# A change to a kernel

A Trainium2 kernel in raw Bass for eight cores. Each change is traced through the code before it is run; then its result is given, and at the end why.

## The inputs

From the reference program:

~~~python
D_MODEL = 1024
BATCH = 2
SEQ = 8192
DEPTH = 1
PLE_DIM = 256
HEAD_DIM = 64
N_ATTN_HEADS = 8
D_ATTN = N_ATTN_HEADS * HEAD_DIM
D_CONV = D_MODEL // 2
D_MIX = D_ATTN + D_CONV
D_IN = 3 * D_ATTN + 2 * D_CONV
CONV_WIDTH = 31
ROPE_DIM = HEAD_DIM // 4
ROPE_THETA = 500000.0
DILATED_PATTERNS = ((128, 1), (512, 4), (2048, 16))
ATTN_BLOCK = 128
N_KEYS = 128
N_EXPERTS = N_KEYS * N_KEYS
PEER_HEADS = 8
PEER_TOPK = 16
D_KEY = 256
PEER_BLOCK = 128
EPS = 1e-6
def setup_inputs(seed: int = 0) -> dict:
    key = jax.random.key(seed)
    ks = jax.random.split(key, 20)
    nrm = lambda k, shape, scale: jax.random.normal(k, shape, jnp.float32) * scale
    gain = lambda k, shape: 1.0 + 0.02 * jax.random.normal(k, shape, jnp.float32)
    return {
        "x": nrm(ks[0], (BATCH, SEQ, D_MODEL), 1.0),
        "p": nrm(ks[1], (DEPTH, BATCH, SEQ, PLE_DIM), 1.0),
        "positions": jnp.broadcast_to(jnp.arange(SEQ, dtype=jnp.int32), (BATCH, SEQ)),
        "norm_mix": gain(ks[2], (DEPTH, D_MODEL)),
        "w_in": nrm(ks[3], (DEPTH, D_MODEL, D_IN), D_MODEL ** -0.5),
        "conv_w": nrm(ks[4], (DEPTH, CONV_WIDTH, D_CONV), CONV_WIDTH ** -0.5),
        "conv_b": nrm(ks[5], (DEPTH, D_CONV), 0.02),
        "conv_ln_g": gain(ks[6], (DEPTH, D_CONV)),
        "conv_ln_b": nrm(ks[7], (DEPTH, D_CONV), 0.02),
        "g_attn_out": gain(ks[8], (DEPTH, D_ATTN)),
        "g_conv_out": gain(ks[9], (DEPTH, D_CONV)),
        "w_out": nrm(ks[10], (DEPTH, D_MIX, D_MODEL), D_MIX ** -0.5),
        "norm_ffn": gain(ks[11], (DEPTH, D_MODEL)),
        "peer_wq": nrm(ks[12], (DEPTH, D_MODEL, PEER_HEADS * D_KEY), D_MODEL ** -0.5),
        "sub_keys": nrm(ks[13], (DEPTH, 2, N_KEYS, D_KEY // 2), (D_KEY // 2) ** -0.5),
        "expert_u": nrm(ks[14], (DEPTH, N_EXPERTS, D_MODEL), D_MODEL ** -0.5),
        "expert_v": nrm(ks[15], (DEPTH, N_EXPERTS, D_MODEL), PEER_HEADS ** -0.5),
        "norm_ple": gain(ks[16], (DEPTH, D_MODEL)),
        "w_ple_gate": nrm(ks[17], (DEPTH, D_MODEL, D_MODEL), D_MODEL ** -0.5),
        "w_ple_proj": nrm(ks[18], (DEPTH, PLE_DIM, D_MODEL), PLE_DIM ** -0.5),
        "final_norm": gain(ks[19], (D_MODEL,)),
    }
~~~

## The kernel

This version passes the check below. Parts that the changes do not touch are left out, as marked.

~~~python
import contextlib
import numpy as np
import concourse.bass as bass
import concourse.mybir as mybir
from concourse.bass_utils import run_bass_kernel_spmd
F32 = mybir.dt.float32
BF16 = mybir.dt.bfloat16
I32 = mybir.dt.int32
U32 = mybir.dt.uint32
AF = mybir.ActivationFunctionType
ALU = mybir.AluOpType
AX = mybir.AxisListType
NCORES = 8
D = 1024
TOK = 2048
HALO = 2048
NT = TOK // 128
NTH = (TOK + HALO) // 128
EPS = 1e-6
PATTERNS = ((128, 1), (512, 4), (2048, 16))
TWO_PI = 6.283185307179586
C1 = 6.28125
C2 = TWO_PI - C1
NB, NDG = 12, 8
def bc(ap, shape):
    return ap.to_broadcast(list(shape))
def build_program():
    nc = bass.Bass("TRN2", target_bir_lowering=False)
    def dt_in(name, shape, dt=F32):
        return nc.dram_tensor(name, list(shape), dt, kind="ExternalInput").ap()
    T = {}
    T["xh"] = dt_in("xh", [NTH * 128, D])
    T["pos_tm"] = dt_in("pos_tm", [128, NTH], I32)
    T["hv"] = dt_in("hv", [128, 1])
    T["invf"] = dt_in("invf", [128, 8])
    T["ident"] = dt_in("ident", [128, 128])
    T["w_in"] = dt_in("w_in", [D, 2560])
    T["g_mix"] = dt_in("g_mix", [128, 8])
    T["mask2"] = dt_in("mask2", [128, 2, 128])
    T["cw"] = dt_in("cw", [128, 4, 31])
    T["convb"] = dt_in("convb_r", [128, 512])
    T["lng"] = dt_in("lng_r", [128, 512])
    T["lnb"] = dt_in("lnb_r", [128, 512])
    T["g_y"] = dt_in("g_y", [128, 8])
    T["w_out"] = dt_in("w_out", [D, D])
    T["out"] = nc.dram_tensor("out", [TOK, D], F32, kind="ExternalOutput").ap()
    T["od"] = nc.dram_tensor("od", [3, TOK, 520], F32, kind="Internal").ap()
    T["h1d"] = nc.dram_tensor("h1d", [TOK, D], F32, kind="Internal").ap()
    T["p_own"] = dt_in("p_own", [TOK, 256])
    T["w_pq"] = dt_in("w_pq", [D, 2048])
    T["skT"] = dt_in("skT", [128, 2, 128])
    T["w_g"] = dt_in("w_g", [D, D])
    T["w_p"] = dt_in("w_p", [256, D])
    T["g_ffn"] = dt_in("g_ffn_r", [128, D])
    T["g_ple"] = dt_in("g_ple", [128, 8])
    T["fn"] = dt_in("fn_r", [128, D])
    T["iota"] = dt_in("iota16", [128, 16])
    T["euv"] = dt_in("euv", [16384, 2 * D])
    T["euvb"] = nc.dram_tensor("euvb", [16384, 2 * D], BF16, kind="Internal").ap()
    T["vd"] = nc.dram_tensor("vd", [NTH * 128, 520], BF16, kind="Internal").ap()
    with contextlib.ExitStack() as outer:
        T["ident_f"] = outer.enter_context(nc.sbuf_tensor("ident_f", [128, 128], F32))
        T["ident_b"] = outer.enter_context(nc.sbuf_tensor("ident_b", [128, 128], BF16))
        T["hv_sb"] = outer.enter_context(nc.sbuf_tensor("hv_sb", [128, 1], F32))
        T["s_ecast"] = outer.enter_context(nc.semaphore("s_ecast"))
        with contextlib.ExitStack() as mid:
            T["qT"] = mid.enter_context(nc.sbuf_tensor("qT", [128, 2, 4, TOK], BF16))
            T["kT"] = mid.enter_context(nc.sbuf_tensor("kT", [128, 4, NTH * 128], BF16))
            T["gluT"] = mid.enter_context(nc.sbuf_tensor("gluT", [128, 4, 128 + TOK], BF16))
            phase_project(nc, T)
            phase_attend(nc, T)
            phase_mix(nc, T)
        phase_peer(nc, T)
    return nc
def phase_project(nc, T):
    with contextlib.ExitStack() as st:
        def sb(name, shape, dt=F32):
            return st.enter_context(nc.sbuf_tensor(name, list(shape), dt))
        def ps(name, shape, dt=F32):
            return st.enter_context(nc.psum_tensor(name, list(shape), dt))
        sems = []
        def sem(name):
            sems.append(st.enter_context(nc.semaphore("A_" + name)))
            return sems[-1]
        qT, kT, gluT = T["qT"], T["kT"], T["gluT"]
        ident_f, ident_b, hv = T["ident_f"], T["ident_b"], T["hv_sb"]
        xh, vd, w_in = T["xh"], T["vd"], T["w_in"]
        W = sb("W_in_bf", [128, 8, 2560], BF16)
        gmix = sb("gmix", [128, 8])
        pos_i = sb("pos_i", [128, NTH], I32)
        pos_f = sb("pos_f", [128, NTH])
        invf = sb("invf_sb", [128, 8])
        ang = sb("ang", [128, NTH, 8])
        sinT = sb("sinT", [128, NTH, 8])
        cosT = sb("cosT", [128, NTH, 8])
        tmpa = [sb(f"tmpa{i}", [128, NTH, 8]) for i in range(2)]
        tmpn = sb("tmpn", [128, NTH, 8])
        tmpi = sb("tmpi", [128, NTH, 8], I32)
        xt = [sb(f"xt{i}", [128, D]) for i in range(2)]
        junk = sb("junk", [128, D], BF16)
        ss = [sb(f"ss{i}", [128, 1]) for i in range(2)]
        rt = [sb(f"rt{i}", [128, 1]) for i in range(2)]
        rstd = [sb(f"rstd{i}", [128, 1]) for i in range(2)]
        xs = [sb(f"xs{i}", [128, D], BF16) for i in range(2)]
        xnT = [sb(f"xnT{i}", [128, 8, 128], BF16) for i in range(2)]
        zc = sb("zc", [128, 1024])
        zb = sb("zb", [128, 1024], BF16)
        rtmp = [sb(f"rtmp{i}", [128, 16, 8]) for i in range(4)]
        vt = [sb(f"vt{i}", [128, 8, 65], BF16) for i in range(2)]
        sg = sb("sg", [128, 512])
        glu = sb("glu", [128, 512], BF16)
        pst = [ps(f"pst{i}", [128, 8, 128], BF16) for i in range(2)]
        ps_qk = ps("ps_qk", [128, 1024])
        ps_v = ps("ps_v", [128, 512])
        ps_ag = ps("ps_ag", [128, 1024])
        pst2 = ps("pst2", [128, 8, 128], BF16)
        s_const, s_qzero, s_w, s_identb = sem("const"), sem("qzero"), sem("w"), sem("identb")
        s_trig, s_sin = sem("trig"), sem("sin")
        s_xt, s_vd = [sem("xt0"), sem("xt1")], [sem("vd0"), sem("vd1")]
        s_sq, s_rt, s_rstd, s_xs, s_xst, s_xnT = sem("sq"), sem("rt"), sem("rstd"), sem("xs"), sem("xst"), sem("xnT")
        s_qk, s_v, s_ag = sem("qk"), sem("v"), sem("ag")
        s_zc, s_vcopy, s_vone, s_vown, s_sg, s_glu = sem("zc"), sem("vcopy"), sem("vone"), sem("vown"), sem("sg"), sem("glu")
        s_rope, s_zcast, s_zb, s_zt, s_gt = sem("rope"), sem("zcast"), sem("zb"), sem("zt"), sem("gt")
        s_q, s_k, s_gluT = sem("q"), sem("k"), sem("gluT")
        FIRST_CONV = NT - 1
        def conv_no(i):
            return i - FIRST_CONV
        with nc.Block() as block:
            @block.sync
            def _(sp):
                sp.dma_start(out=ident_f[:], in_=T["ident"][:, :]).then_inc(s_const, 16)
                sp.dma_start(out=hv[:], in_=T["hv"][:, :]).then_inc(s_const, 16)
                sp.dma_start(out=gmix[:], in_=T["g_mix"][:, :]).then_inc(s_const, 16)
                sp.dma_start(out=pos_i[:], in_=T["pos_tm"][:, :]).then_inc(s_const, 16)
                sp.dma_start(out=invf[:], in_=T["invf"][:, :]).then_inc(s_const, 16)
                def load_x(i):
                    if i >= 2:
                        sp.wait_ge(s_sq, i - 1)
                        sp.wait_ge(s_xs, i - 1)
                    sp.dma_start(out=xt[i % 2][:], in_=xh[i * 128:(i + 1) * 128, :]).then_inc(s_xt[i % 2], 16)
                load_x(0)
                for i in range(NTH):
                    if i + 1 < NTH:
                        load_x(i + 1)
                    sp.wait_ge(s_vcopy, i + 1)
                    if i < NT:
                        sp.wait_ge(s_vone, i + 1)
                    else:
                        sp.wait_ge(s_vown, i - NT + 1)
                    sp.dma_start(out=vd[i * 128:(i + 1) * 128, :], in_=vt[i % 2][:].rearrange("p h e -> p (h e)")).then_inc(s_vd[i % 2], 16)
                sp.wait_ge(s_vd[0], 16 * (NTH // 2))
                sp.wait_ge(s_vd[1], 16 * (NTH // 2))
            @block.gpsimd
            def _(pool):
                pool.memset(qT[:, 0, :, :], 0.0).then_inc(s_qzero, 1)
                pool.memset(qT[:, 1, :, :], 0.0).then_inc(s_qzero, 1)
                for c in range(8):
                    for hh in range(2):
                        pool.dma_start(out=W[:, c, hh * 1280:(hh + 1) * 1280],
                                       in_=w_in[c * 128:(c + 1) * 128, hh * 1280:(hh + 1) * 1280]).then_inc(s_w, 16)
                pool.wait_ge(s_sin, 2)
                for i in range(NTH):
                    own = i >= NT
                    lo, nh = (0, 16) if own else (512, 8)
                    if own:
                        if i >= 2:
                            pool.wait_ge(s_vd[i % 2], 16 * (i // 2))
                        pool.memset(vt[i % 2][:, :, 64:65], 1.0).then_inc(s_vown, 1)
                    zv = zc[:, lo:1024].rearrange("p (h e) -> p h e", e=64)
                    cs = bc(cosT[:, i, :].unsqueeze(1), [128, nh, 8])
                    sn = bc(sinT[:, i, :].unsqueeze(1), [128, nh, 8])
                    z1, z2 = zv[:, :, 0:8], zv[:, :, 8:16]
                    pool.wait_ge(s_zc, i + 1)
                    if i:
                        pool.wait_ge(s_zb, 2 * i)
                    pool.tensor_tensor(out=rtmp[0][:, 0:nh, :], in0=z1, in1=cs, op=ALU.mult).then_inc(s_rope, 1)
                    pool.tensor_tensor(out=rtmp[1][:, 0:nh, :], in0=z2, in1=sn, op=ALU.mult).then_inc(s_rope, 1)
                    pool.tensor_tensor(out=rtmp[2][:, 0:nh, :], in0=z2, in1=cs, op=ALU.mult).then_inc(s_rope, 1)
                    pool.tensor_tensor(out=rtmp[3][:, 0:nh, :], in0=z1, in1=sn, op=ALU.mult).then_inc(s_rope, 1)
            @block.vector
            def _(dve):
                dve.wait_ge(s_const, 80)
                dve.tensor_copy(out=ident_b[:], in_=ident_f[:]).then_inc(s_identb, 1)
                dve.tensor_copy(out=pos_f[:], in_=pos_i[:]).then_inc(s_trig, 1)
                dve.wait_ge(s_trig, 1)
                dve.tensor_tensor(out=ang[:], in0=bc(pos_f[:].unsqueeze(2), [128, NTH, 8]),
                                  in1=bc(invf[:].unsqueeze(1), [128, NTH, 8]), op=ALU.mult).then_inc(s_trig, 1)
                for n, shift in enumerate((0.0, np.pi / 2)):
                    a, t0 = tmpa[n], 2 + 10 * n
                    dve.wait_ge(s_trig, t0)
                    dve.tensor_scalar(out=a[:], in0=ang[:], scalar1=float(shift), scalar2=None, op0=ALU.add).then_inc(s_trig, 1)
                    dve.wait_ge(s_trig, t0 + 1)
                    dve.tensor_scalar(out=tmpn[:], in0=a[:], scalar1=1.0 / TWO_PI, scalar2=0.5, op0=ALU.mult, op1=ALU.add).then_inc(s_trig, 1)
                    dve.wait_ge(s_trig, t0 + 2)
                    dve.tensor_copy(out=tmpi[:], in_=tmpn[:]).then_inc(s_trig, 1)
                    dve.wait_ge(s_trig, t0 + 3)
                    dve.tensor_copy(out=tmpn[:], in_=tmpi[:]).then_inc(s_trig, 1)
                    dve.wait_ge(s_trig, t0 + 4)
                    dve.scalar_tensor_tensor(out=a[:], in0=tmpn[:], scalar=-C1, in1=a[:], op0=ALU.mult, op1=ALU.add).then_inc(s_trig, 1)
                    dve.wait_ge(s_trig, t0 + 5)
                    dve.scalar_tensor_tensor(out=a[:], in0=tmpn[:], scalar=-C2, in1=a[:], op0=ALU.mult, op1=ALU.add).then_inc(s_trig, 1)
                    dve.wait_ge(s_trig, t0 + 6)
                    dve.tensor_scalar(out=tmpn[:], in0=a[:], scalar1=-np.pi, scalar2=TWO_PI, op0=ALU.is_lt, op1=ALU.mult).then_inc(s_trig, 1)
                    dve.wait_ge(s_trig, t0 + 7)
                    dve.tensor_tensor(out=a[:], in0=a[:], in1=tmpn[:], op=ALU.add).then_inc(s_trig, 1)
                    dve.wait_ge(s_trig, t0 + 8)
                    dve.tensor_scalar(out=tmpn[:], in0=a[:], scalar1=np.pi, scalar2=-TWO_PI, op0=ALU.is_gt, op1=ALU.mult).then_inc(s_trig, 1)
                    dve.wait_ge(s_trig, t0 + 9)
                    dve.tensor_tensor(out=a[:], in0=a[:], in1=tmpn[:], op=ALU.add).then_inc(s_trig, 1)
                for n in range(2):
                    dve.wait_ge(s_trig, 22 + n)
                    dve.tensor_scalar(out=tmpa[n][:], in0=tmpa[n][:], scalar1=-3.14159, scalar2=3.14159, op0=ALU.max, op1=ALU.min).then_inc(s_trig, 1)
                def norm(i):
                    b = i % 2
                    dve.wait_ge(s_rt, i + 1)
                    dve.reciprocal(out=rstd[b][:], in_=rt[b][:]).then_inc(s_rstd, 1)
                    dve.wait_ge(s_xt[b], 16 * (i // 2 + 1))
                    dve.wait_ge(s_rstd, i + 1)
                    if i >= 2:
                        dve.wait_ge(s_xst, i - 1)
                    dve.tensor_scalar(out=xs[b][:], in0=xt[b][:], scalar1=rstd[b][:, 0:1], scalar2=None, op0=ALU.mult).then_inc(s_xs, 1)
                    dve.wait_ge(s_xst, i + 1)
                    if i >= 2:
                        dve.wait_ge(s_v, i - 1)
                        if i - 2 >= FIRST_CONV:
                            dve.wait_ge(s_ag, conv_no(i - 2) + 1)
                    dve.tensor_tensor(out=xnT[b][:], in0=pst[b][:], in1=bc(gmix[:].unsqueeze(2), [128, 8, 128]), op=ALU.mult).then_inc(s_xnT, 1)
                norm(0)
                for i in range(NTH):
                    own = i >= NT
                    lo, nh = (0, 16) if own else (512, 8)
                    if i + 1 < NTH:
                        norm(i + 1)
                    if not own:
                        if i >= 2:
                            dve.wait_ge(s_vd[i % 2], 16 * (i // 2))
                        dve.tensor_copy(out=vt[i % 2][:, :, 64:65], in_=bc(hv[:].unsqueeze(1), [128, 8, 1])).then_inc(s_vone, 1)
                    if i >= FIRST_CONV:
                        j = conv_no(i)
# ... lines 240 to 255 left out
                    dve.tensor_copy(out=kT[:, :, i * 128:(i + 1) * 128], in_=pst2[:, 4:8, :]).then_inc(s_k, 1)
            @block.scalar
            def _(act):
                for n, dst in enumerate((sinT, cosT)):
                    act.wait_ge(s_trig, 23 + n)
                    act.activation(out=dst[:], in_=tmpa[n][:], func=AF.Sin).then_inc(s_sin, 1)
                def square(i):
                    b = i % 2
                    act.wait_ge(s_xt[b], 16 * (i // 2 + 1))
                    act.activation(out=junk[:], in_=xt[b][:], func=AF.Square, accum_out=ss[b][:]).then_inc(s_sq, 1)
                    act.wait_ge(s_sq, i + 1)
                    if i >= 2:
                        act.wait_ge(s_rstd, i - 1)
                    act.activation(out=rt[b][:], in_=ss[b][:], func=AF.Sqrt, scale=1.0 / D, bias=EPS).then_inc(s_rt, 1)
                square(0)
                for i in range(NTH):
                    own = i >= NT
                    lo = 0 if own else 512
                    vb = i % 2
                    if i + 1 < NTH:
                        square(i + 1)
                    act.wait_ge(s_qk, i + 1)
                    if i:
                        act.wait_ge(s_zcast, i)
                        act.wait_ge(s_rope, 4 * i)
                    act.copy(out=zc[:, lo:1024], in_=ps_qk[:, lo:1024]).then_inc(s_zc, 1)
                    pv3 = ps_v[:, :].rearrange("p (h e) -> p h e", e=64)
                    act.wait_ge(s_v, i + 1)
                    if i >= 2:
                        act.wait_ge(s_vd[vb], 16 * (i // 2))
                    if own:
                        act.activation(out=vt[vb][:, :, 0:64], in_=pv3, func=AF.Copy).then_inc(s_vcopy, 1)
                    else:
                        act.wait_ge(s_const, 80)
                        act.activation(out=vt[vb][:, :, 0:64], in_=pv3, func=AF.Copy, scale=hv[:, 0:1]).then_inc(s_vcopy, 1)
                    if i >= FIRST_CONV:
                        j = conv_no(i)
                        act.wait_ge(s_ag, j + 1)
                        if j:
                            act.wait_ge(s_glu, j)
                        act.activation(out=sg[:], in_=ps_ag[:, 512:1024], func=AF.Sigmoid).then_inc(s_sg, 1)
                    if own:
                        o = i - NT
                        act.wait_ge(s_zt, i + 1)
                        act.wait_ge(s_qzero, 2)
                        act.activation(out=qT[0:64, 0, :, o * 128:(o + 1) * 128], in_=pst2[0:64, 0:4, :], func=AF.Copy).then_inc(s_q, 1)
                        act.activation(out=qT[64:128, 1, :, o * 128:(o + 1) * 128], in_=pst2[64:128, 0:4, :], func=AF.Copy).then_inc(s_q, 1)
                    if i >= FIRST_CONV:
                        j = conv_no(i)
                        act.wait_ge(s_gt, j + 1)
                        act.copy(out=gluT[:, :, j * 128:(j + 1) * 128], in_=pst2[:, 0:4, :]).then_inc(s_gluT, 1)
            @block.tensor
            def _(pe):
                pe.wait_ge(s_identb, 1)
                def transpose_x(i):
                    b = i % 2
                    pe.wait_ge(s_xs, i + 1)
                    if i >= 2:
                        pe.wait_ge(s_xnT, i - 1)
                    for c in range(7):
                        pe.transpose(out=pst[b][:, c, :], in_=xs[b][:, c * 128:(c + 1) * 128], identity=ident_b[:])
                    pe.transpose(out=pst[b][:, 7, :], in_=xs[b][:, 896:1024], identity=ident_b[:]).then_inc(s_xst, 1)
                def slab(i, out, col0):
                    for c in range(8):
                        mm = pe.matmul(out, lhsT=xnT[i % 2][:, c, :], rhs=W[:, c, col0:col0 + 512], start=(c == 0), stop=(c == 7))
                    return mm
                transpose_x(0)
                for i in range(NTH):
                    own = i >= NT
                    if i + 1 < NTH:
                        transpose_x(i + 1)
                    if i == 0:
                        pe.wait_ge(s_w, 256)
                    pe.wait_ge(s_xnT, i + 1)
                    if i:
                        pe.wait_ge(s_zc, i)
                    if own:
                        slab(i, ps_qk[:, 0:512], 0)
                    slab(i, ps_qk[:, 512:1024], 512).then_inc(s_qk, 1)
                    if i:
                        pe.wait_ge(s_vcopy, i)
                    slab(i, ps_v[:, :], 1024).then_inc(s_v, 1)
                    if i >= FIRST_CONV:
                        j = conv_no(i)
                        if j:
                            pe.wait_ge(s_glu, j)
                        slab(i, ps_ag[:, 0:512], 1536)
                        slab(i, ps_ag[:, 512:1024], 2048).then_inc(s_ag, 1)
                    pe.wait_ge(s_zb, 2 * (i + 1))
                    if i:
                        pe.wait_ge(s_k, i)
                        if i - 1 >= FIRST_CONV:
                            pe.wait_ge(s_gluT, conv_no(i - 1) + 1)
                    for c in range(0 if own else 4, 8):
                        mm = pe.transpose(out=pst2[:, c, :], in_=zb[:, c * 128:(c + 1) * 128], identity=ident_b[:])
                    mm.then_inc(s_zt, 1)
                    if i >= FIRST_CONV:
                        j = conv_no(i)
                        pe.wait_ge(s_glu, j + 1)
                        pe.wait_ge(s_k, i + 1)
                        for c in range(4):
                            mm = pe.transpose(out=pst2[:, c, :], in_=glu[:, c * 128:(c + 1) * 128], identity=ident_b[:])
                        mm.then_inc(s_gt, 1)
        nc.clear_and_free_semaphores(sems)
        nc.all_engine_barrier()
def phase_attend(nc, T):
    with contextlib.ExitStack() as st:
        def sb(name, shape, dt=F32):
            return st.enter_context(nc.sbuf_tensor(name, list(shape), dt))
        def ps(name, shape, dt=F32):
            return st.enter_context(nc.psum_tensor(name, list(shape), dt))
        sems = []
        def sem(name):
            sems.append(st.enter_context(nc.semaphore("B_" + name)))
            return sems[-1]
        qT, kT, vd, od = T["qT"], T["kT"], T["vd"], T["od"]
        vp = sb("vp", [128, 32, 520], BF16)
        mask_f = sb("mask_f", [128, 2, 128])
        mask_b = sb("mask_b", [128, 2, 128], BF16)
        e_sb = [sb(f"e_sb{i}", [128, 4, 2, 128], BF16) for i in range(2)]
        pT = [sb(f"pT{i}", [128, 4, 2, 128], BF16) for i in range(2)]
        o_sb = [sb(f"o_sb{i}", [128, 520]) for i in range(2)]
        ps_s = [ps(f"ps_s{i}", [128, 4, 2, 128]) for i in range(2)]
        ps_o = [ps(f"ps_o{i}", [128, 4, 65]) for i in range(2)]
        s_mask, s_maskb, s_vp = sem("mask"), sem("maskb"), sem("vp")
        s_s, s_e, s_p, s_o, s_ocopy = sem("s"), sem("e"), sem("p"), sem("o"), sem("ocopy")
        s_od = [sem("od0"), sem("od1")]
        blocks = [(pi, d, r, nbq) for pi, (_, d) in enumerate(PATTERNS) for r in range(d) for nbq in range(16 // d, 32 // d)]
        NBLK = len(blocks)
        vp_loads = [4, 8, 24]
        with nc.Block() as block:
            @block.sync
            def _(sp):
                sp.dma_start(out=mask_f[:], in_=T["mask2"][:, :, :]).then_inc(s_mask, 16)
                for pi, (_, d) in enumerate(PATTERNS):
                    vsrc = vd.rearrange("(nbk jk d) f -> jk d nbk f", jk=128, d=d)
                    vpv = vp[:].rearrange("p (r nbk) f -> p r nbk f", r=d)
                    odv = od[pi].rearrange("(nb i d) f -> i d nb f", i=128, d=d)
                    if pi:
                        sp.wait_ge(s_o, 2 * 16 * pi)
                    if d == 1:
                        for g in range(4):
                            sp.dma_start(out=vpv[:, 0, g * 8:(g + 1) * 8, :], in_=vsrc[:, 0, g * 8:(g + 1) * 8, :]).then_inc(s_vp, 16)
                    else:
                        for r in range(d):
                            sp.dma_start(out=vpv[:, r, :, :], in_=vsrc[:, r, :, :]).then_inc(s_vp, 16)
                    for k in range(16 * pi, 16 * pi + 16):
                        _, _, r, nbq = blocks[k]
                        sp.wait_ge(s_ocopy, 2 * (k + 1))
                        sp.dma_start(out=odv[:, r, nbq - 16 // d, :], in_=o_sb[k % 2][:]).then_inc(s_od[k % 2], 16)
                sp.wait_ge(s_od[0], 16 * (NBLK // 2))
                sp.wait_ge(s_od[1], 16 * (NBLK // 2))
            @block.gpsimd
            def _(pool):
                for r in range(16):
                    if r:
                        pool.wait_ge(T["s_ecast"], 16 * r)
                    pool.dma_start(out=T["euvb"][r * 1024:(r + 1) * 1024, :], in_=T["euv"][r * 1024:(r + 1) * 1024, :]).then_inc(T["s_ecast"], 16)
                pool.wait_ge(T["s_ecast"], 256)
            @block.vector
            def _(dve):
                dve.wait_ge(s_mask, 16)
                dve.tensor_copy(out=mask_b[:], in_=mask_f[:]).then_inc(s_maskb, 1)
                dve.wait_ge(s_maskb, 1)
                for k in range(NBLK):
                    for half in range(2):
                        dve.wait_ge(s_e, 2 * k + half + 1)
                        if k:
                            dve.wait_ge(s_o, 2 * (k - 1) + half + 1)
                        dve.tensor_tensor(out=pT[half][:], in0=e_sb[half][:], in1=bc(mask_b[:].unsqueeze(1), [128, 4, 2, 128]),
                                          op=ALU.mult).then_inc(s_p, 1)
            @block.scalar
            def _(act):
                for k in range(NBLK):
                    for half in range(2):
                        act.wait_ge(s_s, 2 * k + half + 1)
                        if k:
                            act.wait_ge(s_p, 2 * (k - 1) + half + 1)
                        act.activation(out=e_sb[half][:], in_=ps_s[half][:], func=AF.Exp, scale=0.125).then_inc(s_e, 1)
                    for half in range(2):
                        act.wait_ge(s_o, 2 * k + half + 1)
                        if k >= 2:
                            act.wait_ge(s_od[k % 2], 16 * (k // 2))
                        act.activation(out=o_sb[k % 2][:, half * 260:(half + 1) * 260], in_=ps_o[half][:].rearrange("p h e -> p (h e)"),
                                       func=AF.Copy).then_inc(s_ocopy, 1)
            @block.tensor
            def _(pe):
                n_vp = 0
                for k, (pi, d, r, nbq) in enumerate(blocks):
                    vpv = vp[:].rearrange("p (r nbk) f -> p r nbk f", r=d)
                    qs = (nbq - 16 // d) * 128 * d + r
                    for half in range(2):
                        if k:
                            pe.wait_ge(s_e, 2 * (k - 1) + half + 1)
                        for hh in range(4):
                            h = half * 4 + hh
                            for kb in range(2):
                                ks = (nbq - 1 + kb) * 128 * d + r
                                mm = pe.matmul(ps_s[half][:, hh, kb, :], lhsT=kT[:, h // 2, ks:ks + 127 * d + 1:d],
                                               rhs=qT[:, h % 2, h // 2, qs:qs + 127 * d + 1:d], start=True, stop=True)
                        mm.then_inc(s_s, 1)
                    if k % 16 == 0:
                        n_vp += (4, 4, 16)[pi]
                        pe.wait_ge(s_vp, 16 * n_vp)
                    for half in range(2):
                        pe.wait_ge(s_p, 2 * k + half + 1)
                        if k:
                            pe.wait_ge(s_ocopy, 2 * (k - 1) + half + 1)
                        for hh in range(4):
                            h = half * 4 + hh
                            for kb in range(2):
                                mm = pe.matmul(ps_o[half][:, hh, :], lhsT=pT[half][:, hh, kb, :], rhs=vpv[:, r, nbq - 1 + kb, h * 65:(h + 1) * 65],
                                               start=(kb == 0), stop=(kb == 1))
                        mm.then_inc(s_o, 1)
        nc.clear_and_free_semaphores(sems)
        nc.all_engine_barrier()
def phase_mix(nc, T):
    with contextlib.ExitStack() as st:
        def sb(name, shape, dt=F32):
            return st.enter_context(nc.sbuf_tensor(name, list(shape), dt))
        def ps(name, shape, dt=F32):
            return st.enter_context(nc.psum_tensor(name, list(shape), dt))
        sems = []
        def sem(name):
            sems.append(st.enter_context(nc.semaphore("C_" + name)))
            return sems[-1]
        gluT, ident_f, ident_b, xh, od, h1d = T["gluT"], T["ident_f"], T["ident_b"], T["xh"], T["od"], T["h1d"]
        Wo = sb("Wo", [128, 8, D], BF16)
        gy = sb("gy", [128, 8])
        cw = sb("cw_sb", [128, 4, 31])
        diagW = sb("diagW", [128, 4, 31, 128], BF16)
        convb = sb("convb", [128, 512])
        lng = sb("lng", [128, 512])
        lnb = sb("lnb", [128, 512])
        o3 = [sb(f"o3_{i}", [128, 3, 520]) for i in range(2)]
# ... lines 491 to 513 left out
        s_yt, s_yT, s_h, s_h1 = sem("yt"), sem("yT"), sem("h"), sem("h1")
        with nc.Block() as block:
            @block.sync
            def _(sp):
                sp.dma_start(out=gy[:], in_=T["g_y"][:, :]).then_inc(s_const, 16)
                sp.dma_start(out=cw[:], in_=T["cw"][:, :, :]).then_inc(s_const, 16)
                sp.dma_start(out=convb[:], in_=T["convb"][:, :]).then_inc(s_const, 16)
                sp.dma_start(out=lng[:], in_=T["lng"][:, :]).then_inc(s_const, 16)
                sp.dma_start(out=lnb[:], in_=T["lnb"][:, :]).then_inc(s_const, 16)
                def load(t):
                    b = t % 2
                    if t >= 2:
                        sp.wait_ge(s_acc, 2 * (t - 1))
                    sp.dma_start(out=o3[b][:], in_=od[:, t * 128:(t + 1) * 128, :].rearrange("a p f -> p a f")).then_inc(s_o3[b], 16)
                    if t >= 2:
                        sp.wait_ge(s_h1, t - 1)
                    sp.dma_start(out=xr[b][:], in_=xh[HALO + t * 128:HALO + (t + 1) * 128, :]).then_inc(s_xr[b], 16)
                load(0)
                for t in range(NT):
                    if t + 1 < NT:
                        load(t + 1)
                    sp.wait_ge(s_h1, t + 1)
                    sp.dma_start(out=h1d[t * 128:(t + 1) * 128, :], in_=h1[t % 2][:]).then_inc(s_h1d[t % 2], 16)
                sp.wait_ge(s_h1d[0], 16 * (NT // 2))
                sp.wait_ge(s_h1d[1], 16 * (NT // 2))
            @block.gpsimd
            def _(pool):
                for c in range(8):
                    pool.dma_start(out=Wo[:, c, :], in_=T["w_out"][c * 128:(c + 1) * 128, :]).then_inc(s_wo, 16)
                pool.wait_ge(s_const, 80)
                for cc in range(4):
                    for j in range(1, 31, 2):
                        pool.tensor_scalar(out=diagW[:, cc, j, :], in0=ident_f[:], scalar1=cw[:, cc, j:j + 1], scalar2=None,
                                           op0=ALU.mult).then_inc(s_diag[1], 1)
                for t in range(NT):
                    pool.wait_ge(s_ln, t + 1)
                    pool.tensor_tensor(out=cs2[:], in0=cs2[:], in1=lng[:], op=ALU.mult).then_inc(s_lng, 1)
                    pool.wait_ge(s_lng, t + 1)
                    pool.tensor_tensor(out=cs2[:], in0=cs2[:], in1=lnb[:], op=ALU.add).then_inc(s_lnb, 1)
            @block.vector
            def _(dve):
                dve.wait_ge(s_const, 80)
                for cc in range(4):
                    for j in range(0, 31, 2):
                        dve.tensor_scalar(out=diagW[:, cc, j, :], in0=ident_f[:], scalar1=cw[:, cc, j:j + 1], scalar2=None,
                                          op0=ALU.mult).then_inc(s_diag[0], 1)
                accf = acc[:].rearrange("p h e -> p (h e)")
                attf = attn[:].rearrange("p h e -> p (h e)")
                for t in range(NT):
                    b = t % 2
                    dve.wait_ge(s_o3[b], 16 * (t // 2 + 1))
                    if t:
                        dve.wait_ge(s_attn, t)
                    dve.tensor_tensor(out=accf, in0=o3[b][:, 0, :], in1=o3[b][:, 1, :], op=ALU.add).then_inc(s_acc, 1)
                    dve.wait_ge(s_acc, 2 * t + 1)
                    dve.tensor_tensor(out=accf, in0=accf, in1=o3[b][:, 2, :], op=ALU.add).then_inc(s_acc, 1)
                    dve.wait_ge(s_acc, 2 * t + 2)
                    dve.reciprocal(out=rden[:], in_=acc[:, :, 64]).then_inc(s_rden, 1)
                    dve.wait_ge(s_rden, t + 1)
                    if t:
                        dve.wait_ge(s_ya, t)
                    dve.tensor_tensor(out=attn[:], in0=acc[:, :, 0:64], in1=bc(rden[:].unsqueeze(2), [128, 8, 64]), op=ALU.mult).then_inc(s_attn, 1)
                    dve.wait_ge(s_art, t + 1)
                    dve.reciprocal(out=sm[2][:], in_=sm[1][:]).then_inc(s_arc, 1)
                    dve.wait_ge(s_arc, t + 1)
                    if t:
                        dve.wait_ge(s_yt, t)
                    dve.tensor_scalar(out=yb[:, 0:512], in0=attf, scalar1=sm[2][:, 0:1], scalar2=None, op0=ALU.mult).then_inc(s_ya, 1)
                    dve.wait_ge(s_conv, t + 1)
                    if t:
                        dve.wait_ge(s_yc, t)
                    dve.tensor_tensor(out=cs[:], in0=ps_c[b][:], in1=convb[:], op=ALU.add).then_inc(s_cs, 1)
                    dve.wait_ge(s_cs, t + 1)
                    dve.bn_stats(out=bst[:], in_=cs[:]).then_inc(s_bst, 1)
                    dve.wait_ge(s_bst, t + 1)
                    dve.bn_aggr(out=mv[:], in_=bst[:]).then_inc(s_mv, 1)
                    dve.wait_ge(s_lrt, t + 1)
                    dve.reciprocal(out=sm[7][:], in_=sm[6][:]).then_inc(s_lrc, 1)
                    dve.wait_ge(s_lrc, t + 1)
                    dve.tensor_scalar(out=cs2[:], in0=cs[:], scalar1=mv[:, 0:1], scalar2=sm[7][:, 0:1], op0=ALU.subtract, op1=ALU.mult).then_inc(s_ln, 1)
                    dve.wait_ge(s_crt, t + 1)
                    dve.reciprocal(out=sm[5][:], in_=sm[4][:]).then_inc(s_crc, 1)
                    dve.wait_ge(s_crc, t + 1)
                    dve.tensor_scalar(out=yb[:, 512:1024], in0=cs[:], scalar1=sm[5][:, 0:1], scalar2=None, op0=ALU.mult).then_inc(s_yc, 1)
                    dve.wait_ge(s_yt, t + 1)
                    if t:
                        dve.wait_ge(s_h, t)
                    dve.tensor_tensor(out=yT[:], in0=ps_t[:], in1=bc(gy[:].unsqueeze(2), [128, 8, 128]), op=ALU.mult).then_inc(s_yT, 1)
                    dve.wait_ge(s_h, t + 1)
                    dve.wait_ge(s_xr[b], 16 * (t // 2 + 1))
                    if t >= 2:
                        dve.wait_ge(s_h1d[b], 16 * (t // 2))
                    dve.tensor_tensor(out=h1[b][:], in0=ps_h[:], in1=xr[b][:], op=ALU.add).then_inc(s_h1, 1)
            @block.scalar
            def _(act):
                attf = attn[:].rearrange("p h e -> p (h e)")
                for t in range(NT):
                    act.wait_ge(s_attn, t + 1)
                    act.activation(out=junk2[:], in_=attf, func=AF.Square, accum_out=sm[0][:]).then_inc(s_asq, 1)
                    act.wait_ge(s_asq, t + 1)
                    act.activation(out=sm[1][:], in_=sm[0][:], func=AF.Sqrt, scale=1.0 / 512, bias=EPS).then_inc(s_art, 1)
                    act.wait_ge(s_mv, t + 1)
                    act.activation(out=sm[6][:], in_=mv[:, 1:2], func=AF.Sqrt, scale=1.0, bias=EPS).then_inc(s_lrt, 1)
                    act.wait_ge(s_lnb, t + 1)
                    act.activation(out=cs[:], in_=cs2[:], func=AF.Silu).then_inc(s_silu, 1)
                    act.wait_ge(s_silu, t + 1)
                    act.activation(out=junk2[:], in_=cs[:], func=AF.Square, accum_out=sm[3][:]).then_inc(s_csq, 1)
                    act.wait_ge(s_csq, t + 1)
                    act.activation(out=sm[4][:], in_=sm[3][:], func=AF.Sqrt, scale=1.0 / 512, bias=EPS).then_inc(s_crt, 1)
            @block.tensor
            def _(pe):
                def conv(t):
                    b = t % 2
                    if t >= 2:
                        pe.wait_ge(s_cs, t - 1)
                    for cc in range(4):
                        if t == 0:
                            pe.wait_ge(s_diag[0], 16 * (cc + 1))
                            pe.wait_ge(s_diag[1], 15 * (cc + 1))
                        for j in range(31):
                            col = 128 + t * 128 - 30 + j
                            mm = pe.matmul(ps_c[b][:, cc * 128:(cc + 1) * 128], lhsT=gluT[:, cc, col:col + 128], rhs=diagW[:, cc, j, :],
                                           start=(j == 0), stop=(j == 30))
                    mm.then_inc(s_conv, 1)
                conv(0)
                for t in range(NT):
                    if t + 1 < NT:
                        conv(t + 1)
                    pe.wait_ge(s_ya, t + 1)
                    pe.wait_ge(s_yc, t + 1)
                    if t:
                        pe.wait_ge(s_yT, t)
                    for c in range(8):
                        mm = pe.transpose(out=ps_t[:, c, :], in_=yb[:, c * 128:(c + 1) * 128], identity=ident_b[:])
                    mm.then_inc(s_yt, 1)
                    if t == 0:
                        pe.wait_ge(s_wo, 128)
                    pe.wait_ge(s_yT, t + 1)
                    if t:
                        pe.wait_ge(s_h1, t)
                    for hf in range(2):
                        for c in range(8):
                            mm = pe.matmul(ps_h[:, hf * 512:(hf + 1) * 512], lhsT=yT[:, c, :], rhs=Wo[:, c, hf * 512:(hf + 1) * 512],
                                           start=(c == 0), stop=(c == 7))
                    mm.then_inc(s_h, 1)
        nc.clear_and_free_semaphores(sems)
        nc.all_engine_barrier()
def phase_peer(nc, T):
    with contextlib.ExitStack() as st:
        def sb(name, shape, dt=F32):
            return st.enter_context(nc.sbuf_tensor(name, list(shape), dt))
        def ps(name, shape, dt=F32):
            return st.enter_context(nc.psum_tensor(name, list(shape), dt))
        sems = []
        def sem(name):
            sems.append(st.enter_context(nc.semaphore("D_" + name)))
            return sems[-1]
        ident_f, ident_b, h1d, euvb = T["ident_f"], T["ident_b"], T["h1d"], T["euvb"]
        Wq = sb("Wq", [128, 8, 2048], BF16)
        Wg = sb("Wg", [128, 8, D], BF16)
# ... lines 674 to 708 left out
        actg = sb("actg", [128, 128])
        sm = [sb(f"dsm{i}", [128, 1]) for i in range(9)]
        junk = sb("junkd", [128, D], BF16)
        uvb = [sb(f"uvb{i}", [128, 2 * D], BF16) for i in range(NB)]
        dg = [sb(f"dg{i}", [128, 128], BF16) for i in range(NDG)]
        h2 = sb("h2", [128, D])
        xn3b = sb("xn3b", [128, D], BF16)
        xn3T = sb("xn3T", [128, 8, 128], BF16)
        sgm = sb("sgm", [128, D])
        pt = [sb(f"pt{i}", [128, 256]) for i in range(3)]
        ptb = sb("ptb", [128, 256], BF16)
        pTT = sb("pTT", [128, 2, 128], BF16)
        ps_t = ps("psd_t", [128, 8, 128], BF16)
        ps_tb = ps("psd_tb", [128, 8, 128], BF16)
        ps_pq = ps("ps_pq", [128, 4, 128])
        ps_sc = ps("ps_sc", [128, 4, 128])
        ps_y = ps("ps_y", [128, D])
        ps_g = ps("ps_g", [128, D])
        s_const, s_sk, s_wq, s_wg, s_wp = sem("const"), sem("sk"), sem("wq"), sem("wg"), sem("wp")
        s_h1t, s_pt, s_out = [sem("h1t0"), sem("h1t1")], [sem("pt0"), sem("pt1"), sem("pt2")], sem("out")
        s_uv = [sem(f"uv{i}") for i in range(NB)]
        s_fsq, s_frt, s_frc, s_xn2, s_xn2b, s_ft, s_xn2T = (sem("fsq"), sem("frt"), sem("frc"), sem("xn2"), sem("xn2b"), sem("ft"),
                                                            sem("xn2T"))
        s_pq, s_pqT, s_sc, s_ssb = sem("pq"), sem("pqT"), sem("sc"), sem("ssb")
        s_top, s_eidx, s_esub, s_exp, s_gate = sem("top"), sem("eidx"), sem("esub"), sem("exp"), sem("gate")
        s_dot, s_gelu, s_actg, s_dg, s_y, s_h2 = sem("dot"), sem("gelu"), sem("actg"), sem("dg"), sem("y"), sem("h2")
        s_bsq, s_brt, s_brc, s_xn3b, s_bt, s_xn3T = sem("bsq"), sem("brt"), sem("brc"), sem("xn3b"), sem("bt"), sem("xn3T")
        s_g, s_sgm, s_ptb, s_ptt, s_pTT, s_p, s_gp, s_h3 = (sem("g"), sem("sgm"), sem("ptb"), sem("ptt"), sem("pTT"), sem("p"),
                                                            sem("gp"), sem("h3"))
        s_osq, s_ort, s_orc, s_outt = sem("osq"), sem("ort"), sem("orc"), sem("outt")
        def pq_step(g, q):
            return 5 + 6 * g + q
        def half_step(hp):
            return 30 + 2 * hp
        def cand_step(h):
            return 64 + 3 * h
        PER_TILE = 16 * 5 + 2 + 8 * 5 + 4 + 6 + 1
        def run(parts, k):
            for p in parts:
                while p[1] is not None and p[1] <= k:
                    p[1] = next(p[0], None)
        def started(gen):
            return [gen, next(gen, None)]
        with nc.Block() as block:
            @block.sync
            def _(sp):
                sp.dma_start(out=skf[:], in_=T["skT"][:, :, :]).then_inc(s_const, 16)
                sp.dma_start(out=gffn[:], in_=T["g_ffn"][:, :]).then_inc(s_const, 16)
                sp.dma_start(out=fnr[:], in_=T["fn"][:, :]).then_inc(s_const, 16)
                sp.dma_start(out=gple[:], in_=T["g_ple"][:, :]).then_inc(s_const, 16)
                sp.dma_start(out=iota[:], in_=T["iota"][:, :]).then_inc(s_const, 16)
                def load(t):
                    if t >= 2:
                        sp.wait_ge(s_h2, t - 1)
                    sp.dma_start(out=h1t[t % 2][:], in_=h1d[t * 128:(t + 1) * 128, :]).then_inc(s_h1t[t % 2], 16)
                    if t >= 3:
                        sp.wait_ge(s_ptb, t - 2)
                    sp.dma_start(out=pt[t % 3][:], in_=T["p_own"][t * 128:(t + 1) * 128, :]).then_inc(s_pt[t % 3], 16)
                load(0)
                for t in range(NT):
                    if t + 1 < NT:
                        load(t + 1)
                    if t:
                        sp.wait_ge(s_outt, t)
                        sp.dma_start(out=T["out"][(t - 1) * 128:t * 128, :], in_=outt[:]).then_inc(s_out, 16)
                sp.wait_ge(s_outt, NT)
                sp.dma_start(out=T["out"][(NT - 1) * 128:NT * 128, :], in_=outt[:]).then_inc(s_out, 16)
                sp.wait_ge(s_out, 16 * NT)
            @block.gpsimd
            def _(pool):
                for c in range(8):
                    pool.dma_start(out=Wq[:, c, :], in_=T["w_pq"][c * 128:(c + 1) * 128, :]).then_inc(s_wq, 16)
                for c in range(8):
                    pool.dma_start(out=Wg[:, c, :], in_=T["w_g"][c * 128:(c + 1) * 128, :]).then_inc(s_wg, 16)
                for c in range(2):
                    pool.dma_start(out=Wp[:, c, :], in_=T["w_p"][c * 128:(c + 1) * 128, :]).then_inc(s_wp, 16)
                for t in range(NT):
                    pool.wait_ge(s_eidx, t + 1)
                    for k in range(128):
                        n = t * 128 + k
                        b = n % NB
                        if n >= NB:
                            pool.wait_ge(s_y, n - NB + 1)
                        pool.indirect_dma_start(out=uvb[b][:], out_offset=None, in_=euvb[:, :],
                                                in_offset=bass.IndirectOffsetOnAxis(ap=eidx[t % 2][:, k:k + 1], axis=0)).then_inc(s_uv[b], 16)
            @block.vector
            def _(dve):
                def top16(src, scr, vout, iout, at):
                    dve.max(out=vout[:, 0:8], in_=src).then_inc(s_top, 1)
                    dve.wait_ge(s_top, at + 1)
                    dve.max_index(out=iout[:, 0:8], in_max=vout[:, 0:8], in_values=src).then_inc(s_top, 1)
                    dve.match_replace(out=scr, in_to_replace=vout[:, 0:8], in_values=src, imm_value=-1e30).then_inc(s_top, 1)
                    dve.wait_ge(s_top, at + 3)
                    dve.max(out=vout[:, 8:16], in_=scr).then_inc(s_top, 1)
                    dve.wait_ge(s_top, at + 4)
                    dve.max_index(out=iout[:, 8:16], in_max=vout[:, 8:16], in_values=scr).then_inc(s_top, 1)
                def front(t):
                    s = t % 2
                    at = t * PER_TILE
                    yield 0
                    dve.wait_ge(s_frt, t + 1)
                    dve.reciprocal(out=sm[2][:], in_=sm[1][:]).then_inc(s_frc, 1)
                    dve.wait_ge(s_frc, t + 1)
                    dve.wait_ge(s_h1t[s], 16 * (t // 2 + 1))
                    if t:
                        dve.wait_ge(s_xn2b, t)
                    dve.scalar_tensor_tensor(out=xn2[:], in0=h1t[s][:], scalar=sm[2][:, 0:1], in1=gffn[:], op0=ALU.mult, op1=ALU.mult).then_inc(s_xn2, 1)
                    for hp in range(16):
                        yield half_step(hp)
                        if hp % 4 == 0:
                            dve.wait_ge(s_ssb, 4 * t + hp // 4 + 1)
                        top16(s_sb[:, hp * 128:(hp + 1) * 128], s2[:, hp * 128:(hp + 1) * 128], v16[:, hp, :], i16[:, hp, :], at + 5 * hp)
                    at += 80
                    yield 62
                    v16v = v16[:].rearrange("p (h two) k -> p h two k", two=2)
                    i16v = i16f[:].rearrange("p (h two) k -> p h two k", two=2)
                    dve.wait_ge(s_top, at)
                    dve.tensor_copy(out=i16f[:], in_=i16[:]).then_inc(s_top, 1)
                    dve.tensor_tensor(out=cand[:], in0=bc(v16v[:, :, 0, :].unsqueeze(3), [128, 8, 16, 16]),
                                      in1=bc(v16v[:, :, 1, :].unsqueeze(2), [128, 8, 16, 16]), op=ALU.add).then_inc(s_top, 1)
                    at += 2
                    dve.wait_ge(s_top, at)
                    for h in range(8):
                        yield cand_step(h)
                        top16(cand[:, h, :, :].rearrange("p a b -> p (a b)"), s2[:, h * 256:(h + 1) * 256], ts[:, h, :], tc[:, h, :], at + 5 * h)
                    at += 40
                    yield 88
                    dve.wait_ge(s_top, at)
                    dve.tensor_single_scalar(out=ta[:], in_=tc[:], scalar=4, op=ALU.logical_shift_right).then_inc(s_top, 1)
                    dve.tensor_single_scalar(out=tb[:], in_=tc[:], scalar=15, op=ALU.bitwise_and).then_inc(s_top, 1)
                    dve.wait_ge(s_top, at + 2)
                    dve.tensor_copy(out=taf[:], in_=ta[:]).then_inc(s_top, 1)
                    dve.tensor_copy(out=tbf[:], in_=tb[:]).then_inc(s_top, 1)
                    at += 4
                    oh = s_sb[:].rearrange("p (h j a) -> p h j a", h=8, j=16)
                    for half, (sel, dst) in enumerate(((taf, i1), (tbf, i2))):
                        yield 90 + 3 * half
                        dve.wait_ge(s_top, at)
                        dve.tensor_tensor(out=oh, in0=bc(sel[:].unsqueeze(3), [128, 8, 16, 16]),
                                          in1=bc(iota[:].unsqueeze(1).unsqueeze(1), [128, 8, 16, 16]), op=ALU.is_equal).then_inc(s_top, 1)
                        yield 91 + 3 * half
                        dve.wait_ge(s_top, at + 1)
                        dve.tensor_tensor(out=oh, in0=oh, in1=bc(i16v[:, :, half, :].unsqueeze(2), [128, 8, 16, 16]), op=ALU.mult).then_inc(s_top, 1)
                        yield 92 + 3 * half
                        dve.wait_ge(s_top, at + 2)
                        dve.reduce_sum(out=dst[:], in_=oh, axis=AX.X).then_inc(s_top, 1)
                        at += 3
                    yield 96
                    dve.wait_ge(s_top, at)
                    dve.scalar_tensor_tensor(out=eidf[:], in0=i1[:].rearrange("p h j -> p (h j)"), scalar=128.0,
                                             in1=i2[:].rearrange("p h j -> p (h j)"), op0=ALU.mult, op1=ALU.add).then_inc(s_top, 1)
                    dve.wait_ge(s_top, at + 1)
                    dve.tensor_copy(out=eidx[s][:], in_=eidf[:]).then_inc(s_eidx, 1)
# ... lines 862 to 916 left out
                run([started(back(NT - 1))], 999)
            @block.scalar
            def _(act):
                def front(t):
# ... lines 921 to 992 left out
                run([started(back(NT - 1))], 999)
            @block.tensor
            def _(pe):
                def front(t):
# ... lines 997 to 1076 left out
def host_inputs(inputs):
# ... lines 1078 to 1093 left out
    shared.update({
# ... lines 1095 to 1106 left out
        "iota16": rep(np.arange(16, dtype=np.float32)),
        "euv": np.concatenate([np.asarray(inputs["expert_u"][0], np.float32), np.asarray(inputs["expert_v"][0], np.float32)], axis=1),
    })
    pp = np.asarray(inputs["p"], np.float32)
# ... lines 1111 to 1127 left out
def kernel(**inputs):
    nc = build_program()
    maps = host_inputs(inputs)
    res = run_bass_kernel_spmd(nc, maps, core_ids=list(range(NCORES)))
    out = np.zeros((2, 8192, D), np.float32)
    for c in range(NCORES):
        b, j = c // 4, c % 4
        out[b, j * TOK:(j + 1) * TOK] = res.results[c]["out"]
    return out
~~~

## The check

Each version is built for the chip and then run in the instruction-level simulator with its race detector on. The run must end, and the outputs must be finite and agree with the reference within bounds. A version can fail by a data race, a semaphore race, a deadlock, NaN or inf, wrong values, a read of memory that it has not written, or a refusal by the build. The simulator fills memory that was never written with NaN and refuses most reads of bytes that still belong to an earlier tile. The race detector takes semaphore waits and drains, with what follows from them, as order. Queue order serves between TensorE's matmuls and transposes, except in the row-tile case below; on another engine it does not order a compute instruction's write after an earlier compute instruction's read, whatever the distance. It also counts as data races, when nothing orders them, two engines on one PSUM bank and 32-partition quadrant, reads included; two matmuls from different row tiles of one tiling mode into one bank and quadrant; and two Pool instructions in which different Q7 cores both read or both write the same 16 partitions, the cores being counted from each operand's start partition. A wait on an engine's compute instruction covers its earlier compute instructions. Most reads of SBUF or PSUM bytes last written under another tensor's name are refused, padding included.

## Change 1, to the kernel above

~~~diff
--- before.py
+++ after.py
@@ -159,7 +159,13 @@
                         pool.dma_start(out=W[:, c, hh * 1280:(hh + 1) * 1280],
                                        in_=w_in[c * 128:(c + 1) * 128, hh * 1280:(hh + 1) * 1280]).then_inc(s_w, 16)
                 pool.wait_ge(s_sin, 2)
+                pool.wait_ge(s_w, 256)
                 for i in range(NTH):
+                    if i % 2 == 0:
+                        r = i // 2
+                        if r >= 2:
+                            pool.wait_ge(T["s_ecast"], 16 * (r - 1))
+                        pool.dma_start(out=T["euvb"][r * 1024:(r + 1) * 1024, :], in_=T["euv"][r * 1024:(r + 1) * 1024, :]).then_inc(T["s_ecast"], 16)
                     own = i >= NT
                     lo, nh = (0, 16) if own else (512, 8)
                     if own:
@@ -405,13 +411,6 @@
                         sp.dma_start(out=odv[:, r, nbq - 16 // d, :], in_=o_sb[k % 2][:]).then_inc(s_od[k % 2], 16)
                 sp.wait_ge(s_od[0], 16 * (NBLK // 2))
                 sp.wait_ge(s_od[1], 16 * (NBLK // 2))
-            @block.gpsimd
-            def _(pool):
-                for r in range(16):
-                    if r:
-                        pool.wait_ge(T["s_ecast"], 16 * r)
-                    pool.dma_start(out=T["euvb"][r * 1024:(r + 1) * 1024, :], in_=T["euv"][r * 1024:(r + 1) * 1024, :]).then_inc(T["s_ecast"], 16)
-                pool.wait_ge(T["s_ecast"], 256)
             @block.vector
             def _(dve):
                 dve.wait_ge(s_mask, 16)
@@ -782,6 +781,7 @@
                     pool.dma_start(out=Wg[:, c, :], in_=T["w_g"][c * 128:(c + 1) * 128, :]).then_inc(s_wg, 16)
                 for c in range(2):
                     pool.dma_start(out=Wp[:, c, :], in_=T["w_p"][c * 128:(c + 1) * 128, :]).then_inc(s_wp, 16)
+                pool.wait_ge(T["s_ecast"], 256)
                 for t in range(NT):
                     pool.wait_ge(s_eidx, t + 1)
                     for k in range(128):
~~~

### Trace

1. The hunks in order.
 - Hunk 1 (phase_project, gpsimd) adds `pool.wait_ge(s_w, 256)` after the `s_sin` wait. On even `i` it adds a casting DMA of 1024 rows from `euv` to `euvb`, `+16` on `s_ecast`, with a throttle wait `16 * (r - 1)` from r = 2.
 - Hunk 2 (phase_attend) removes the whole gpsimd block: 16 casts, their waits `16 * r`, and the closing wait for 256.
 - Hunk 3 (phase_peer, gpsimd) adds `pool.wait_ge(T["s_ecast"], 256)` after the weight loads.

2. `pool.wait_ge(s_w, 256)`: could it hang? The 16 W loads (8 c × 2 hh) sit ahead of it on the same queue and give 16 × 16 = 256, exactly the full total. PE waits for the same value at i = 0. Nothing those loads need depends on Pool going further, so it is met. As it asks for the sum of every increment, any completion order leads to the same meaning.

3. Coverage of the casts. NTH = (2048 + 2048)/128 = 32, so even i = 0, 2, ..., 30 gives r = 0..15. Rows r*1024 to r*1024 + 1023 cover 0..16383 once, with no overlap between two DMAs. fp32 to bf16 is a cast, which the Trainium skill's DMA page ties to the GpSimd queue; it is issued there. Operands match the removed lines, so shapes and legality are unchanged, and no SBUF tensor is added.

4. Values on `s_ecast`, trip by trip.
 - i = 0, r = 0: no wait, DMA 0 issued.
 - i = 2, r = 1: the guard `if r >= 2` is false, so DMA 1 is issued without any wait on DMA 0.
 - i = 4, r = 2: `wait_ge(s_ecast, 16)`. Two DMAs have been issued, worth up to 32.
 - i = 16, r = 8: wait 112, with DMAs 0..7 issued, worth up to 128.
 - i = 30, r = 15: wait 224, with 0..14 issued, worth up to 240.

5. Does a value of 16 at r = 2 name DMA 0? Each of the 16 SDMA engines posts its own +1 as its share lands, and the DMA page says that two in-flight DMAs sharing a semaphore can satisfy such a wait with a mixture, advising one semaphore per in-flight slot. Nine increments of DMA 0 and seven of DMA 1 reach 16 with neither complete. Issue on one Pool queue does not close this, since completion is not order of issue.

6. Does something between i = 0 and i = 4 order DMA 0 before DMA 1? Pool's waits there are `s_zc`, `s_zb` and, once own, `s_vd`. None of those chains (ACT copy, DVE cast, vt store) follows from a cast landing. A long time passes, but time is not an order. The removed code waited `16 * r` before each issue, so one cast was outstanding and its waits were exact. The new `16 * (r - 1)` always lies one DMA short of what has been issued; the ambiguity appears at r = 2 and recurs through r = 15.

7. Does the ambiguous wait guard data? No: casts write disjoint rows, read an input nobody writes, and reuse no slot. Values would therefore come out right, and no data race follows from it. The check nevertheless counts a wait that different increments can meet as a fault of its own.

8. Consumers. The gathers read `euvb` only after hunk 3's wait for 256 on the same Pool queue; 16 × 16 = 256 is the sum of all increments, so it is exact. `s_ecast` belongs to `outer` and is not in any phase's `sems`, so `clear_and_free_semaphores(sems)` leaves it alone.

9. Removed block. No other engine in phase_attend's printed code waits on `s_ecast` or on a Pool increment, so a block without gpsimd leaves no wait unmet. In project, the new throttle waits depend only on DMAs already issued; Pool can stall, with ACT and PE behind it, but each cast ends by itself, so there is no cycle.

10. New Pool neighbours: the DMA precedes the `vt` memset and rope instructions, touching DRAM only; `rtmp`, `zc` and `vt` keep their waits. The left-out parts of back and front are not needed here.

11. Weighing: coverage, the final wait and liveness all hold. The fault is the throttle on one shared semaphore with two casts in flight, present on every build from r = 2. The forecast is a semaphore race at that wait; the remaining doubt is whether the detector treats two DMAs of one Pool queue as ordered in their increments.

Verdict before the run: it fails with a semaphore race (chance of passing: 12 in 100).

### Result

The version failed with a semaphore race.

~~~text
SemaphoreRace: Pool (I-288) waits for semaphore $100 s_ecast >= 16, which can be met by Pool (I-263) (incremented it to 16) and also by Pool (I-275) (incremented it to 32): on hardware the wait may pass after either.
~~~

## Trying a fix

Steps 4 to 6 found this fault: I-288 is the r = 2 throttle for `s_ecast` >= 16, with I-263 and I-275, casts 0 and 1, both outstanding. A repair must make each wait count every issued cast; `16 * r` from r = 1 needs no second semaphore.

~~~diff
--- before.py
+++ after.py
@@ -164,6 +164,6 @@
                     if i % 2 == 0:
                         r = i // 2
-                        if r >= 2:
-                            pool.wait_ge(T["s_ecast"], 16 * (r - 1))
+                        if r:
+                            pool.wait_ge(T["s_ecast"], 16 * r)
                         pool.dma_start(out=T["euvb"][r * 1024:(r + 1) * 1024, :], in_=T["euv"][r * 1024:(r + 1) * 1024, :]).then_inc(T["s_ecast"], 16)
                     own = i >= NT
~~~

Before cast r exactly r casts have been issued, so `16 * r` is their whole sum and only one cast is ever in flight. `s_ecast` is not cleared at the end of the project phase, and the wait for 256 in `phase_peer` covers cast 15. Pool may stall longer, yet each awaited cast is already issued, so no cycle arises. A fault hidden behind the first remains possible, mainly around the block left without a gpsimd part. Chance of passing: 91 in 100.

The patched version passed the check.

The run confirms that the exact throttle passes the check with the casts issued in `phase_project`; the patched version was not run on a chip. The patch closes the fault with more order than needed: cast r now waits for cast r - 1, though their rows are disjoint. That gives up the second cast in flight, which the change had allowed. The try's sentence that a repair must make each wait count every issued cast is too strict. Two semaphores, one for even r and one for odd r, with a wait for `16 * (r // 2)` on the cast's own semaphore before it is issued and a wait for 128 on each before the gathers, would close the race and keep two casts in flight.

## Why change 1 failed

Where the increments are those of DMAs, a wait for at least a count must count every increment that is ordered neither after the wait nor after the increments that it counts. At r = 2 the wait for 16 counts one cast's worth, while casts 0 and 1 are both issued before it and neither is ordered after the other, so the message names both. The removed loop kept the rule, with one cast outstanding.

On a chip the early pass would not corrupt this kernel's data: the casts write disjoint rows of `euvb`, the wait protects no reused buffer, and the final wait for 256 is the full total. Only the throttle loosens (not run).

The trace in hindsight. Steps 4 to 6 decided it, and they hold. The result settles the doubt in step 11 about whether one Pool queue orders the increments of two DMAs: it does not. Step 7 holds too, by the code; that the message names only the semaphore race would not alone prove it. The pass of the patched version bears out steps 8 and 9 on the final wait and on the block without a gpsimd part. Step 10 left back and front unseen without leaning on them.

To carry over. When a throttle on DMA issue is loosened from one transfer in flight to two, check that each wait on their semaphore counts every increment that is ordered neither after the wait nor after the increments that it counts. The increments of two transfers issued on one queue are not ordered by that, so two in flight with a wait for the older one need a semaphore each, even where the wait guards no data.
